# Decoder layer with gated MLPs, attention, short convolution and gated embedding projection

A Trainium2 kernel in Tile, and a series of changes to it. Each change is traced through the code, then its result is given.

The kernel keeps 1056 token columns as eight blocks `X[k]` and works on them in pieces of 384, 384 and 288 columns or in two chunks of 528; nearly every buffer is a fixed range of one arena, placed by `at`. An fp32 operand is split into a float32r high part (ScalarE) and a remainder (VectorE), and three TensorE products per operand pair accumulate in PSUM. Thirty-four projection weight units pass through two raw buffers, loaded by `pump_dma` and split by `split_one`, with the counters in `st` deciding how far loads and splits run ahead. `DownProj.run` walks sixteen weight blocks that alternate between `DWAT[0]` and `DWAT[1]`, visits all three pieces per block, and calls a hook during the second half. Tile generates the semaphores from the order of accesses in the code, so a range may be reused only when the code issues the old tile's last read before the new tile's first write.

## The inputs

The reference program's inputs, by name, type and shape:

~~~text
x_prompt: float32 [1, 1024, 1024]
x_sample: float32 [8, 4, 1024]
p_prompt: float32 [1, 1, 1024, 256]
p_sample: float32 [1, 8, 4, 256]
cache_k: float32 [1, 8, 128, 2, 64]
cache_v: float32 [1, 8, 128, 2, 64]
state_conv: float32 [1, 8, 2, 512]
rel_bias: float32 [32, 8]
g_ffn1: float32 [1, 1024]
w1_gate: float32 [1, 1024, 2816]
w1_up: float32 [1, 1024, 2816]
w1_down: float32 [1, 2816, 1024]
g_mix: float32 [1, 1024]
w_in: float32 [1, 1024, 2304]
q_norm: float32 [1, 64]
k_norm: float32 [1, 64]
sinks: float32 [1, 8]
w_conv: float32 [1, 3, 512]
w_out: float32 [1, 1024, 1024]
g_ffn2: float32 [1, 1024]
w2_gate: float32 [1, 1024, 2816]
w2_up: float32 [1, 1024, 2816]
w2_down: float32 [1, 2816, 1024]
g_ple: float32 [1, 1024]
w_ple_gate: float32 [1, 1024, 1024]
w_ple_proj: float32 [1, 256, 1024]
~~~

## The kernel

This version passes the check below. Parts that the changes do not touch are left out, as marked.

~~~python
from contextlib import ExitStack
import concourse.bass as bass
import concourse.tile as tile
from concourse import mybir
from concourse._compat import with_exitstack
F32 = mybir.dt.float32
F32R = mybir.dt.float32r
I32 = mybir.dt.int32
AF = mybir.ActivationFunctionType
ALU = mybir.AluOpType
AX = mybir.AxisListType
P = 128
D = 1024
KT = 8
SEQ = 1024
NS = 32
NT = 1056
NB = 8
FF = 22
EPS = 1e-6
NEG = -1e30
CS = [0, 384, 768]
CW = [384, 384, 288]
CT = [3, 3, 3]
HC = 528
HH = 264
LEAD = 3
HT = 11
TBL = 383
PITCH = 8 * TBL
G1, GM, G2, GP = 0, 8, 16, 24
WC = 32
GQ, GK = 44, 45
SK, SKS = 46, 54
BD = 56
BO = 64
NVEC = 66
HALF = [slice(0, 64), slice(64, 128)]
ARENA = 49152
OPAT = [
# ... lines 41 to 43 left out
WAT = {5: 31680, 4: 32704, 6: 33728, 7: 34752, 1: 37888, 2: 38912, 3: 39936}
WS = 40960
WRAW = 43008
GAT, NG = 46080, 3
THAT = 47664
HAT = [8448, 16896, 25344]
DWAT = [40960, 31680]
STAGE = [35904 + 384 * i for i in range(13)] + [45184 + 384 * i for i in range(9)]
XNAT = [
    [35904 + 768 * k for k in range(6)] + [45184, 45952],
    [8448 + 768 * k for k in range(8)],
    [16896 + 576 * k for k in range(8)],
]
UAT = [40960, 14848, 31680, 33728]
URAW = [43008, 44032]
SLOT = [21504 + 1056 * i for i in range(9)] + [46720, 47776]
WOUT2 = [21504 + 2048 * i for i in range(4)]
@with_exitstack
def tile_decoder_layer(
    ctx, tc, xT, peT, vecs, ident_d, table, onehot, w1gu, w1d, win, wout, w2gu, w2d, wpp, wpg,
    kcT, vc, stT, yT, kwpT, vwp, cvp, kwsT, vws, cvs,
):
    nc = tc.nc
    PS = bass.MemoryType.PSUM
    const = ctx.enter_context(tc.tile_pool(name="const", bufs=1))
    work = ctx.enter_context(tc.tile_pool(name="work", bufs=2))
    small = ctx.enter_context(tc.tile_pool(name="small", bufs=2))
    dram = ctx.enter_context(tc.tile_pool(name="dram", bufs=1, space=bass.MemoryType.DRAM))
    mm = ctx.enter_context(tc.tile_pool(name="mm", bufs=5, space=PS))
    sm = ctx.enter_context(tc.tile_pool(name="sm", bufs=3, space=PS))
    base = nc.sbuf_usable_end // 32 * 32 - 4 * ARENA
    placed = {}
    def at(name, o, n, dt=F32, rows=P):
        assert o + n <= ARENA
        key = (name, o, n)
        if key not in placed:
            placed[key] = nc.alloc_sbuf_tensor_at(f"{name}_a{o}", [P, n], dt, offset=base + 4 * o).ap()
        return placed[key][:rows]
    xr = at("x", 0, KT * NT).rearrange("p (k t) -> p k t", k=KT)
    X = [xr[:, k] for k in range(KT)]
    def slot(i, shape, dt, name):
        n = 1
        for s in shape[1:]:
            n *= s
        v = at(name, SLOT[i], n, dt)
        return v.rearrange("p (a b) -> p a b", b=shape[2]) if len(shape) == 3 else v.rearrange("p (a b c) -> p a b c", b=shape[2], c=shape[3]) if len(shape) == 4 else v
    def wtile(name, shape=None, dt=F32):
        return work.tile(shape or [P, HC], dt, name=name, tag="wk", bufs=6)
    def psb(pool=None):
        return (pool or mm).tile([P, 512], F32, name="ps", tag="ps")
# ... lines 94 to 97 left out
    def after(d, fn):
        queue.append((now[0] + d, seq[0], fn))
        seq[0] += 1
    def run_first():
        queue.sort(key=lambda q: q[:2])
        queue.pop(0)[2]()
    def need(flag):
        while flag not in flags:
            run_first()
    RAW, HL = 2, 4
    units, raws, parts = [], {}, {}
    st = {"dma": 0, "split": 0, "done": 0, "end": 0}
    def unit_at(i):
        return WOUT2[i - 22] if 22 <= i < 26 else UAT[(i - 26 if i > 25 else i) % 4]
    def pump_dma():
        while st["dma"] < st["end"] and st["dma"] < st["split"] + RAW:
            i = st["dma"]
            t = at("wraw", URAW[i % 2], 1024)
            nc.sync.dma_start(out=t, in_=units[i])
            raws[i] = t
            st["dma"] += 1
    def split_one():
        i = st["split"]
        pump_dma()
        raw = raws.pop(i)
        hi = at("whi", unit_at(i), 1024, F32R)
        lo = at("wlo", unit_at(i) + 1024, 1024, F32R)
        nc.scalar.copy(out=hi, in_=raw)
        nc.vector.tensor_tensor(out=lo, in0=raw, in1=hi.bitcast(F32), op=ALU.subtract)
        parts[i] = (hi, lo)
        st["split"] += 1
        pump_dma()
    def can_split():
        i = st["split"]
        room = st["done"] >= 18 if 22 <= i < 26 else i < st["done"] + HL
        return i < st["end"] and room
    def wget(i):
        while i not in parts:
            assert can_split(), (i, st)
            split_one()
        return parts[i]
    def wdone(i):
        assert i == st["done"], (i, st)
        parts.pop(i)
        st["done"] += 1
    def tick(split=True):
        now[0] += 1
        if split and can_split():
            split_one()
        while queue and min(queue)[0] <= now[0]:
            run_first()
    def drain():
        while queue:
            run_first()
    UNIT = {}
    def add_units(name, ap, n):
        UNIT[name] = len(units)
        for i in range(n):
            units.append(ap[i])
    add_units("win", win, 18)
    add_units("wout", wout, 8)
    add_units("wpg", wpg, 8)
    xin = xT.rearrange("p (k t) -> p k t", k=KT)
    xs_d = dram.tile([P, KT, NT], F32, name="xs_d")
    xm_d = dram.tile([P, KT, NT], F32, name="xm_d")
    hd = dram.tile([FF, P, NT], F32, name="hd")
    pp_d = dram.tile([P, KT, NT], F32, name="pp_d")
    vec = const.tile([P, NVEC], F32, name="vec")
    ident = const.tile([P, P], F32, name="ident")
    ones = const.tile([P, 1], F32, name="ones")
    nc.vector.memset(ones, 1.0)
    nc.scalar.dma_start(out=vec, in_=vecs)
    nc.scalar.dma_start(out=ident, in_=ident_d)
    warm = wtile("warm", shape=[P, P])
    nc.vector.memset(warm, 0.0)
    wps = psb(sm)
    for _ in range(12):
        nc.tensor.matmul(wps[:, :P], lhsT=warm, rhs=warm, start=True, stop=True)
    xnh, xnl = [None] * 3, [None] * 3
    accs = [None] * 3
    rbs = {}
    def rsqrt_chain(*parts):
        for ms, y, t in parts:
            nc.vector.tensor_scalar(
                out=y.bitcast(I32), in0=ms.bitcast(I32), scalar1=-0.5, scalar2=float(0x5F3759DF),
                op0=ALU.mult, op1=ALU.add,
            )
        for _ in range(3):
            for ms, y, t in parts:
                nc.vector.scalar_tensor_tensor(out=t, in0=y, scalar=-0.5, in1=y, op0=ALU.mult, op1=ALU.mult)
            for ms, y, t in parts:
                nc.vector.tensor_tensor(out=t, in0=t, in1=ms, op=ALU.mult)
            for ms, y, t in parts:
                nc.vector.scalar_tensor_tensor(out=y, in0=t, scalar=1.5, in1=y, op0=ALU.add, op1=ALU.mult)
    def small_chain(ms, y, n):
        rsqrt_chain((ms, y, small.tile([P, n], F32, name="nt", tag=f"nt{n}", bufs=1 if n > 6 else 2)))
    def tiles_of(c):
        return [(i, i * P, min(P, CW[c] - i * P)) for i in range(CT[c])]
    def cols(c):
        return slice(CS[c], CS[c] + CW[c])
    def square(c, k):
        W = CW[c]
        if k == 0:
            accs[c] = at("acc", SLOT[10] + CS[c], W)
            nc.scalar.activation(out=accs[c], in_=X[k][:, cols(c)], func=AF.Square)
        else:
            sq = wtile("sq")
            nc.scalar.activation(out=sq[:, :W], in_=X[k][:, cols(c)], func=AF.Square)
            nc.gpsimd.tensor_tensor(out=accs[c], in0=accs[c], in1=sq[:, :W], op=ALU.add)
    def xn_tiles(c):
        W = CW[c]
        xnh[c] = [at("xnh", o, W, F32R) for o in XNAT[c]]
        xnl[c] = [at("xnl", o + W, W, F32R) for o in XNAT[c]]
    def prep(c, k, g):
        if k == 0:
            xn_tiles(c)
        gc = vec[:, g + k:g + k + 1]
        nc.scalar.activation(out=xnh[c][k], in_=X[k][:, cols(c)], func=AF.Identity, scale=gc)
        nc.vector.scalar_tensor_tensor(out=xnl[c][k], in0=X[k][:, cols(c)], scalar=gc, in1=xnh[c][k].bitcast(F32), op0=ALU.mult, op1=ALU.subtract)
    def rb_of(name, s):
        if name not in rbs:
            rbs[name] = slot(s, [P, NT], F32, "rb")
        return rbs[name]
    def norm_r(c, name, s, d=2):
        W = CW[c]
        def stat():
            ps = psb(sm)
            nc.tensor.matmul(ps[:, :W], lhsT=ones.broadcast_to([P, P]), rhs=accs[c][:, :W], start=True, stop=True)
            ms = wtile("ms")
            t = wtile("nt")
            rb = rb_of(name, s)[:, CS[c]:CS[c] + W]
            with tc.high_priority(offset=1):
                nc.vector.tensor_scalar(out=ms[:, :W], in0=ps[:, :W], scalar1=1.0 / D, scalar2=EPS, op0=ALU.mult, op1=ALU.add)
                halves = [slice(0, W // 2), slice(W // 2, W)]
                rsqrt_chain(*[(ms[:, h], rb[:, h], t[:, h]) for h in halves])
            flags.add((name, c))
        after(d, stat)
    def rbc(name, c):
        need((name, c))
        return rbs[name][:, CS[c]:CS[c] + CW[c]]
    def mm_group(ps, W, pairs, before=None):
        n = len(pairs)
        for k, (wh, wl, xh, xl) in enumerate(pairs):
            nc.tensor.matmul(ps[:, :W], lhsT=wh, rhs=xh, start=(k == 0), stop=False)
            nc.tensor.matmul(ps[:, :W], lhsT=wl, rhs=xh, start=False, stop=False)
            nc.tensor.matmul(ps[:, :W], lhsT=wh, rhs=xl, start=False, stop=(k == n - 1))
    def proj(u, c, mid=None):
        wh, wl = wget(u)
        ps = psb()
        W = CW[c]
        pairs = [(wh[:, k * P:(k + 1) * P], wl[:, k * P:(k + 1) * P], xnh[c][k], xnl[c][k]) for k in range(KT)]
        mm_group(ps, W, pairs)
        return ps
    OPS = (1, 5, 2, 6, 7, 3, 4)
    def split(hi, lo, src, neg=False):
        if neg:
            nc.scalar.activation(out=hi, in_=src, func=AF.Identity, scale=-1.0)
            nc.vector.scalar_tensor_tensor(out=lo, in0=src, scalar=-1.0, in1=hi.bitcast(F32), op0=ALU.mult, op1=ALU.subtract)
        else:
            nc.scalar.copy(out=hi, in_=src)
            nc.vector.tensor_tensor(out=lo, in0=src, in1=hi.bitcast(F32), op=ALU.subtract)
    wn_ = [0]
    def wload(gu, j):
        r = []
        for i in range(4):
            t = at("wr", WRAW + 512 * (wn_[0] % 6), 512)
            wn_[0] += 1
            nc.sync.dma_start(out=t, in_=gu[j, i])
            r.append(t)
        return r
    def whl(base):
        return at("wh", base, 512, F32R), at("wl", base + 512, 512, F32R)
    class Weights:
        def __init__(self, gu, j):
            r = wload(gu, j)
            s = [at("ws", WS + 512 * i, 512) for i in range(4)]
            add = nc.gpsimd.tensor_tensor
            add(out=s[0], in0=r[2], in1=r[3], op=ALU.add)
            add(out=s[1], in0=s[0], in1=r[0], op=ALU.add)
            add(out=s[2], in0=r[0], in1=r[2], op=ALU.add)
            add(out=s[3], in0=s[1], in1=r[1], op=ALU.add)
            self.of = {1: r[0], 2: r[1], 3: s[3], 4: r[3], 5: s[0], 6: s[1], 7: s[2]}
            self.w = {}
        def split(self, o):
            self.w[o] = whl(WAT[o])
            split(self.w[o][0], self.w[o][1], self.of[o])
        def __getitem__(self, o):
            return self.w[o]
    def lead_weights(gu, j):
        r = wload(gu, j)
        places = [WAT[6], WAT[7], WAT[3], WS] if j % 2 else [WAT[1], WAT[2], WAT[5], WAT[4]]
        w = []
        for i in range(4):
            w.append(whl(places[i]))
            nc.scalar.copy(out=w[i][0], in_=r[i])
            nc.vector.tensor_tensor(out=w[i][1], in0=r[i], in1=w[i][0].bitcast(F32), op=ALU.subtract)
        return w
    def op_at(c, o):
        if c == 1 and o in (5, 6):
            k0 = 4 * (o - 5)
            return [[(k0 + 2 * part + kp) * NT for kp in range(2)] for part in range(2)]
        return [[OPAT[c][o] + 1056 * part + 528 * kp for kp in range(2)] for part in range(2)]
    def op_t(c, o, part, kp):
        return at(f"b{'hl'[part]}{o}_{c}", op_at(c, o)[part][kp], 2 * HH, F32R)
    def op_pair(c, o, part, kp):
        return op_t(c, o, part, kp).rearrange("p (k t) -> p k t", k=2)
    def op_k(c, o, part, k):
        return op_t(c, o, part, k // 2)[:, HH * (k % 2):HH * (k % 2 + 1)]
    class Quad:
        def __init__(self, w, c):
            self.w, self.ch, self.follow = w, c, None
        def product(self, o, ps, start):
            wh, wl = self.w[o]
            for k in range(4):
                ks = slice(k * P, (k + 1) * P)
                last = k == 3
                bh, bl = op_k(self.ch, o, 0, k), op_k(self.ch, o, 1, k)
                nc.tensor.matmul(ps[:, :HH], lhsT=wh[:, ks], rhs=bh, start=(start and k == 0), stop=False, skip_group_check=True)
                nc.tensor.matmul(ps[:, :HH], lhsT=wl[:, ks], rhs=bh, start=False, stop=False, skip_group_check=True)
                nc.tensor.matmul(ps[:, :HH], lhsT=wh[:, ks], rhs=bl, start=False, stop=last, skip_group_check=True)
        def step(self, o):
            if o == 1:
                self.b = psb()
            elif o == 5:
                self.c = psb()
            elif o == 2:
                self.a = psb()
            ps = self.b if o in (1, 6, 7, 4) else self.c if o in (5, 3) else self.a
            self.product(o, ps, o in (1, 5, 2))
            getattr(self, f"out{o}")()
            if self.follow:
                self.follow.split(o)
    def segment(q, p):
        for o, of in ((1, q), (5, q), (7, p), (2, q), (6, q), (3, p), (4, p)):
            if of:
                of.step(o)
    gn = [0]
    def g_tile():
        t = at("g", GAT + 528 * (gn[0] % NG), 528).rearrange("p (i t) -> p i t", i=2)
        gn[0] += 1
        return t
    tn = [0]
    def th_tile():
        t = at("th", THAT + HH * (tn[0] % 2), HH)
        tn[0] += 1
        return t
    class GateUp(Quad):
        def __init__(self, w, j, c):
            super().__init__(w, c)
            self.j = j
            self.g = g_tile()
# ... lines 349 to 353 left out
        def out1(self):
            nc.scalar.copy(out=self.g[:, 0], in_=self.b[:, :HH])
        def out5(self):
            pass
# ... lines 358 to 399 left out
    nrb = [None, None]
    def chunk(k, c):
        return X[k][:, c * HC:(c + 1) * HC]
    def n_square(c, k):
        e = k % 2
        if k == 0:
            nacc[c] = [None, None]
        if k < 2:
            nacc[c][e] = wtile("acc")
            nc.scalar.activation(out=nacc[c][e], in_=chunk(k, c), func=AF.Square)
        else:
            sq = wtile("sq")
            nc.scalar.activation(out=sq, in_=chunk(k, c), func=AF.Square)
            eng = nc.vector if e else nc.gpsimd
            eng.tensor_tensor(out=nacc[c][e], in0=nacc[c][e], in1=sq, op=ALU.add)
    def n_stat(c):
        acc = nacc[c]
        p2 = psb(sm)
        ms = small.tile([P, 2, 3], F32, name="nms", tag="nms")
        r = small.tile([P, 2, 3], F32, name="nr", tag="nr")
        nc.vector.memset(ms, 1.0)
        rows = [(0, P), (P, P), (2 * P, HH - 2 * P)]
        for h in range(2):
            for i, (o, n) in enumerate(rows):
                col = p2[:n, 3 * h + i:3 * h + i + 1]
                for e in range(2):
                    nc.tensor.matmul(col, lhsT=acc[e][:, h * HH + o:h * HH + o + n], rhs=ones, start=(e == 0), stop=(e == 1))
        p2v = p2[:, 0:6].rearrange("p (h i) -> p h i", h=2)
        n = rows[2][1]
        nc.vector.tensor_scalar(out=ms[:, :, 0:2], in0=p2v[:, :, 0:2], scalar1=1.0 / D, scalar2=EPS, op0=ALU.mult, op1=ALU.add)
        nc.vector.tensor_scalar(out=ms[:n, :, 2], in0=p2v[:n, :, 2], scalar1=1.0 / D, scalar2=EPS, op0=ALU.mult, op1=ALU.add)
        small_chain(ms.rearrange("p h i -> p (h i)"), r.rearrange("p h i -> p (h i)"), 6)
        rb = nrb[c] = wtile("rb")
        for h in range(2):
            p3 = psb(sm)
            for i, (o, n) in enumerate(rows):
                nc.tensor.matmul(p3[:, o:o + n], lhsT=r[:n, h, i:i + 1].broadcast_to([n, P]), rhs=ident[:n, :n], start=True, stop=True)
            nc.scalar.copy(out=rb[:, h * HH:(h + 1) * HH], in_=p3[:, :HH])
    def block(c, kk, h):
        o = c * HC + h * HH
        return xr[:, kk:kk + 2, o:o + HH]
    def split_op(c, o, kp, src, neg=False):
        split(op_pair(c, o, 0, kp), op_pair(c, o, 1, kp), src, neg)
    def n_y(c, kp, g, j):
        for i in range(2):
            kk = 2 * kp + i + 4 * j
            nc.vector.scalar_tensor_tensor(
                out=chunk(kk, c), in0=chunk(kk, c), scalar=vec[:, g + kk:g + kk + 1], in1=nrb[c], op0=ALU.mult, op1=ALU.mult,
            )
        for h in range(2):
            split_op(c, ((1, 0), (2, 3))[j][h], kp, block(c, 2 * kp + 4 * j, h))
# ... lines 451 to 465 left out
    def n_t4(c, kp):
        t = tmp3("nt4")
        nc.gpsimd.tensor_tensor(out=t, in0=tcell[c, kp], in1=block(c, 2 * kp + 4, 0), op=ALU.add)
        split_op(c, 4, kp, t, True)
    def chunk0_steps(g):
        return [lambda: n_stat(0)] + [lambda kp=kp, j=j: n_y(0, kp, g, j) for j in range(2) for kp in range(2)]
    def gate_up(gu, g, lw, steps, before_end):
        lead = {0: lw}
        bg = list(steps)
        def run(j, c, per=1):
            for _ in lead_group(lead[j], j, c, g_tile()):
                for _ in range(per):
                    if bg:
                        bg.pop(0)()
                now[0] += 1
        n1 = len(bg)
        lead[1] = lead_weights(gu, 1)
        run(0, 0, -(-n1 // 8))
        run(1, 0, -(-n1 // 8))
        while bg:
            bg.pop(0)()
        for kp in range(2):
            for f in (n_t5, n_t7, n_t6, n_t4):
                bg.append(lambda f=f, kp=kp: f(0, kp))
        for kp in range(2):
            bg.append(lambda kp=kp: n_t5(1, kp))
        run(0, 1)
        lead[2] = lead_weights(gu, 2)
        run(1, 1)
        run(2, 0)
        while bg:
            bg.pop(0)()
        run(2, 1)
        w = Weights(gu, LEAD)
        for o in OPS:
            w.split(o)
        for kp in range(2):
            for f in (n_t7, n_t6, n_t4):
                f(1, kp)
        prev = None
        for j in range(LEAD, FF):
            for c in range(2):
                q = GateUp(w, j, c)
                if c and j + 1 < FF:
                    q.follow = w = Weights(gu, j + 1)
                segment(q, prev)
                prev = q
                before_end(j, c)
        segment(None, prev)
    def h_hi(c, q):
        return at("hh", HAT[c] + 2 * q * CW[c], CW[c], F32R)
    def h_lo(c, q):
        return at("hl", HAT[c] + (2 * q + 1) * CW[c], CW[c], F32R)
    def h_raw(c, q):
        return at("hr", HAT[c] + (2 * q + 1) * CW[c], CW[c])
    def h_load(q, c, t):
        nc.sync.dma_start(out=t, in_=hd[q, :, CS[c]:CS[c] + CW[c]])
    def h_split(c, q, t):
        hi, lo = h_hi(c, q), h_lo(c, q)
        nc.scalar.copy(out=hi, in_=t)
        nc.vector.tensor_tensor(out=lo, in0=t, in1=hi.bitcast(F32), op=ALU.subtract)
    class DownProj:
        def __init__(self, dn, src, hook):
            self.dn, self.src, self.hook = dn, src, hook
            self.w = {}
            self.pre = {}
        def wload(self, i):
            half, m = divmod(i, KT)
            o = DWAT[i % 2]
            hi, lo = at("dwh", o, HT * P, F32R), at("dwl", o + HT * P, HT * P, F32R)
            raw = at("dwr", o + 2 * HT * P, HT * P)
            nc.sync.dma_start(out=raw, in_=self.dn[half, m])
            nc.scalar.copy(out=hi, in_=raw)
            nc.vector.tensor_tensor(out=lo, in0=raw, in1=hi.bitcast(F32), op=ALU.subtract)
            self.w[i] = (hi, lo)
        def early(self, j, c):
            if j == FF - 3 and c == 1:
                for q in range(10):
                    o = q * NT + HC if q < 8 else THAT + 2 * HH + 384 * (q - 8)
                    self.pre[q] = at("hr", o, CW[0])
                    h_load(q, 0, self.pre[q])
            if j == FF - 1 and c == 0:
                self.wload(0)
            if j == FF - 1 and c == 1:
                for q in range(10):
                    h_split(0, q, self.pre[q])
                h_load(10, 0, h_raw(0, 10))
                h_split(0, 10, h_raw(0, 10))
        def inplace(self, c):
            for q in range(HT):
                t = h_raw(c, q)
                h_load(q, c, t)
                h_split(c, q, t)
        def load_x(self, m):
            nc.sync.dma_start(out=X[m], in_=self.src[:, m])
        def stage(self, c):
            self.pre = {}
            for q in range(HT):
                t = at("hr", STAGE[q + (HT if c == 1 else 0)], CW[0])[:, :CW[c]]
                h_load(HT + q, c, t)
                self.pre[c, q] = t
        def staged(self, c):
            for q in range(HT):
                h_split(c, q, self.pre[c, q])
        def group(self, i, c):
            wh, wl = self.w[i]
            m = i % KT
            ps = psb()
            W = CW[c]
            pairs = [(wh[:, q * P:(q + 1) * P], wl[:, q * P:(q + 1) * P], h_hi(c, q), h_lo(c, q)) for q in range(HT)]
            mm_group(ps, W, pairs)
            x = X[m][:, cols(c)]
            nc.vector.scalar_tensor_tensor(out=x, in0=ps[:, :W], scalar=0.25, in1=x, op0=ALU.mult, op1=ALU.add)
            tick()
        def run(self):
            self.inplace(1)
            self.load_x(0)
            self.load_x(1)
            self.wload(1)
            self.inplace(2)
            for m in range(2, KT):
                self.load_x(m)
            pre = {}
            for i in range(2 * KT):
                for c in range(3):
                    self.group(i, c)
                    if i == KT - 1:
                        self.pre = pre[c]
                        self.staged(c)
                        if c == 0:
                            self.stage(2)
                            pre[2] = self.pre
                    if i >= KT:
                        self.hook(i - KT, c)
                if i + 2 < 2 * KT:
                    self.wload(i + 2)
                if i == 2:
                    for c in (0, 1):
                        self.stage(c)
                        pre[c] = self.pre
    tb_d = dram.tile([8, TBL], F32, name="tb_d")
    rep_d = dram.tile([P, PITCH], F32, name="rep_d")
    bs_d = dram.tile([P, 2, 132], F32, name="bs_d")
    def bias_table():
        tb = const.tile([33, 8], F32, name="tb")
        oh = wtile("oh", shape=[33, TBL])
        nc.gpsimd.dma_start(out=tb, in_=table)
        nc.gpsimd.dma_start(out=oh, in_=onehot)
        ps = psb(sm)
        nc.tensor.matmul(ps[:8, :TBL], lhsT=tb, rhs=oh, start=True, stop=True)
        t = wtile("tbv", shape=[8, TBL])
        nc.vector.tensor_copy(out=t, in_=ps[:8, :TBL])
        nc.gpsimd.dma_start(out=tb_d, in_=t)
        flat = tb_d.rearrange("h m -> (h m)")
        nc.gpsimd.dma_start(out=rep_d, in_=flat.unsqueeze(0).broadcast_to([P, PITCH]))
    pv = peT.rearrange("p (k t) -> p k t", k=2)
    PL = 14784
# ... lines 623 to 628 left out
    pout = [at("po", PL + 12480 + 528 * i, 528) for i in range(4)]
    def pe_load(raw, src, s):
        for k in range(2):
            nc.sync.dma_start(out=raw[k][:, s], in_=src(k)[:, s])
    def pe_split(raw, hi, lo, s):
        for k in range(2):
            nc.scalar.copy(out=hi[k][:, s], in_=raw[k][:, s])
            nc.vector.tensor_tensor(out=lo[k][:, s], in0=raw[k][:, s], in1=hi[k][:, s].bitcast(F32), op=ALU.subtract)
    pn = [0]
    def pe_group(m, c):
        o = pout[pn[0] % 4]
        pn[0] += 1
        for h in range(2):
            ps = psb()
            s = slice(c * HC + h * HH, c * HC + (h + 1) * HH)
            ms = slice(m * P, (m + 1) * P)
            for k in range(2):
                nc.tensor.matmul(ps[:, :HH], lhsT=qh[k][:, ms], rhs=ph[k][:, s], start=(k == 0), stop=False)
                nc.tensor.matmul(ps[:, :HH], lhsT=ql[k][:, ms], rhs=ph[k][:, s], start=False, stop=False)
                nc.tensor.matmul(ps[:, :HH], lhsT=qh[k][:, ms], rhs=pl[k][:, s], start=False, stop=(k == 1))
            if h:
                nc.scalar.copy(out=o[:, h * HH:(h + 1) * HH], in_=ps[:, :HH])
            else:
                nc.vector.tensor_copy(out=o[:, h * HH:(h + 1) * HH], in_=ps[:, :HH])
        nc.sync.dma_start(out=pp_d[:, m, c * HC:(c + 1) * HC], in_=o)
    wsrc = lambda k: wpp[k]
    psrc = lambda k: pv[:, k]
    s0, s1 = slice(0, 512), slice(512, 1024)
    t0_, t1_ = slice(0, HC), slice(HC, NT)
    pe_load(qraw, wsrc, s0)
    pe_load(praw, psrc, t0_)
    pe_split(qraw, qh, ql, s0)
    pe_split(praw, ph, pl, t0_)
    pe_load(praw, psrc, t1_)
    pe_load(qraw, wsrc, s1)
    for k in range(KT):
        nc.sync.dma_start(out=chunk(k, 0), in_=xin[:, k, 0:HC])
    for m in range(4):
        pe_group(m, 0)
    pe_split(praw, ph, pl, t1_)
    for m in range(4):
        pe_group(m, 1)
    pe_split(qraw, qh, ql, s1)
    for k in range(KT):
        n_square(0, k)
    lw1 = lead_weights(w1gu, 0)
    for k in range(KT):
        nc.sync.dma_start(out=chunk(k, 1), in_=xin[:, k, HC:NT])
    steps0 = chunk0_steps(G1)
    for m in range(4, 8):
        for c in range(2):
            pe_group(m, c)
            if m > 4 and steps0:
                steps0.pop(0)()
    while steps0:
        steps0.pop(0)()
    def chunk1_steps(g, squares):
        s = [lambda k=k: n_square(1, k) for k in range(KT)] if squares else []
        s.append(lambda: n_stat(1))
        return s + [lambda kp=kp, j=j: n_y(1, kp, g, j) for j in range(2) for kp in range(2)]
    def mid_hook(m, c):
        square(c, m)
        if c == 0:
            prep(0, m, GM)
        if c == 2:
            nc.sync.dma_start(out=xm_d[:, m], in_=X[m])
        if m == 6 and c == 2:
            st["end"] = 2
        if m == KT - 1:
            norm_r(c, "nm", 9, 4 if c < 2 else 2)
            if c:
                prep(c, m, GM)
            if c < 2:
                for k in range(KT - 1):
                    prep(c + 1, k, GM)
    dp = DownProj(w1d, xin, mid_hook)
    def at_end(j, c):
        if j == 8 and c == 1:
            bias_table()
        dp.early(j, c)
    gate_up(w1gu, G1, lw1, chunk1_steps(G1, True), at_end)
    dp.run()
    st["end"] = 26
    mix = [at("mix", KT * CS[c], KT * CW[c]).rearrange("p (k w) -> p k w", k=KT) for c in range(3)]
    U0 = UNIT["win"]
    ks = [slot(0, [P, 1056], F32R, "ks0"), slot(10, [P, 1056], F32R, "ks1")]
    kend = at("kend", 31520, 160)
    vtm = slot(1, [P, 8, P], F32, "vtm")
    vsm = at("vsm", 45056, P, rows=NS)
    bias = [slot(2 + kv, [P, 4, 256], F32, f"bias{kv}") for kv in range(2)]
    kct = slot(6, [P, 8, P], F32, "kct")
    vct = slot(8, [P, 8, P], F32, "vct")
    misc = at("misc", 31008, 512)
    bs = misc[:, 0:264].rearrange("p (k w) -> p k w", k=2)
    qs = misc[:, 264:392].rearrange("p (i t) -> p i t", t=NS)
    bn = misc[:, 392:456].rearrange("p (k b t) -> p k b t", k=2, t=4)
    sst = at("sst", 14592, 64).rearrange("p (i b s) -> p i b s", i=4, b=8)
    rep_f = rep_d.rearrange("q m -> (q m)")
    rows = rep_f[127:127 + 127 * (PITCH - 1)].rearrange("(q r) -> q r", r=PITCH - 1)
    lastrow = rep_f[127 + 127 * (PITCH - 1):]
    for h in range(8):
        o = h * TBL
        nc.gpsimd.dma_start(out=bias[h // 4][:127, h % 4], in_=rows[:, o:o + 256])
        nc.gpsimd.dma_start(out=bias[h // 4][127:128, h % 4], in_=lastrow[o:o + 256].unsqueeze(0))
        nc.gpsimd.dma_start(
            out=bs_d[(h % 4) * NS:(h % 4 + 1) * NS, h // 4].rearrange("(b t) k -> b t k", t=4),
            in_=rows[0:4, o:o + 132].unsqueeze(0).broadcast_to([8, 4, 132]),
        )
    nc.gpsimd.dma_start(out=bs, in_=bs_d)
    nc.gpsimd.dma_start(out=kct, in_=kcT.rearrange("p (b w) -> p b w", b=8))
    nc.gpsimd.dma_start(out=vct, in_=vc.rearrange("p (b w) -> p b w", b=8))
# ... lines 740 to 743 left out
    def k_evac(c, ps):
        W = CW[c]
# ... lines 746 to 749 left out
        def stat():
            p2 = psb(sm)
            ms = small.tile([P, 3, 2], F32, name="kms", tag="kms")
            r = small.tile([P, 3, 2], F32, name="kr", tag="kr")
            nc.vector.memset(ms, 1.0)
            for i, o, n in tiles_of(c):
                nc.tensor.matmul(p2[:n, 2 * i:2 * i + 2], lhsT=sq[:, o:o + n], rhs=bo, start=True, stop=True)
            nf = 3 if c < 2 else 2
            nc.vector.tensor_scalar(out=ms[:, :nf], in0=p2[:, :2 * nf].rearrange("p (i h) -> p i h", h=2), scalar1=1.0 / 64, scalar2=EPS, op0=ALU.mult, op1=ALU.add)
            if nf < 3:
                nc.vector.tensor_scalar(out=ms[:NS, 2], in0=p2[:NS, 4:6], scalar1=1.0 / 64, scalar2=EPS, op0=ALU.mult, op1=ALU.add)
            small_chain(ms.rearrange("p i h -> p (i h)"), r.rearrange("p i h -> p (i h)"), 6)
            def bc():
                p3 = psb(sm)
                for i, o, n in tiles_of(c):
                    for kv in range(2):
                        nc.tensor.matmul(p3[kv * 64:(kv + 1) * 64, o:o + n], lhsT=r[:n, i, kv:kv + 1].broadcast_to([n, 64]), rhs=ident[:n, :n], start=True, stop=True)
                nc.vector.scalar_tensor_tensor(out=kg[:, :W], in0=kg[:, :W], scalar=vec[:, GK:GK + 1], in1=p3[:, :W], op0=ALU.mult, op1=ALU.mult)
                sl = slice(CS[c], CS[c] + W)
                for kv in range(2):
                    own, other = HALF[kv], HALF[1 - kv]
                    nc.scalar.copy(out=ks[kv][own, sl], in_=kg[own, :W])
                    nc.vector.tensor_tensor(out=ks[kv][other, sl], in0=kg[own, :W], in1=ks[kv][own, sl].bitcast(F32), op=ALU.subtract)
                flags.add(("k", c))
                if c == 2:
                    nc.scalar.copy(out=kend, in_=kg[:, 128:288])
                    nc.sync.dma_start(out=kwpT, in_=kend[:, 0:P])
                    nc.sync.dma_start(out=kwsT[:, :, 124:128], in_=kend[:, P:].rearrange("p (b s) -> p b s", s=4))
            after(2, bc)
        after(2, stat)
    def v_evac(c, ps):
        W = CW[c]
# ... lines 782 to 799 left out
    def q_evac(i, c, ps):
        W = CW[c]
# ... lines 802 to 806 left out
        def stat():
            p2 = psb(sm)
            for t, o, n in tiles_of(c):
                nc.tensor.matmul(p2[:n, 2 * t:2 * t + 2], lhsT=sq[:, o:o + n], rhs=bo, start=True, stop=True)
            nf = 3 if c < 2 else 2
            nc.vector.tensor_scalar(out=msq[:, 3 * c:3 * c + nf, i], in0=p2[:, :2 * nf].rearrange("p (t h) -> p t h", h=2), scalar1=1.0 / 64, scalar2=EPS, op0=ALU.mult, op1=ALU.add)
            if nf < 3:
                nc.vector.tensor_scalar(out=msq[:NS, 8, i], in0=p2[:NS, 4:6], scalar1=1.0 / 64, scalar2=EPS, op0=ALU.mult, op1=ALU.add)
            flags.add(("q", i, c))
            if i == 3 and c == 2:
                rqf = rq.rearrange("p t i h -> p (t i h)")
                small_chain(msq.rearrange("p t i h -> p (t i h)"), rqf, 72)
                nc.vector.tensor_scalar(out=rqf, in0=rqf, scalar1=0.125, scalar2=None, op0=ALU.mult)
                after(1, q_sample)
# ... lines 821 to 834 left out
    def block_tasks(b):
# ... lines 836 to 839 left out
        S, PT, cell = [None, None], [None, None], {}
        def split():
            qh = slot(8, [P, 4, 2, P], F32R, "qh")
            ql = at("ql", 31008, 512, F32R).rearrange("p (i q) -> p i q", i=4)
            cell["q"] = qh, ql
            for kv in range(2):
                own, other = HALF[kv], HALF[1 - kv]
                q = mix[c][own, :, qo:qo + P][:, 0:4]
                nc.scalar.copy(out=qh[own, :, kv], in_=q)
                nc.scalar.copy(out=qh[other, :, kv], in_=q)
                nc.vector.tensor_tensor(out=ql[own], in0=q, in1=qh[own, :, kv].bitcast(F32), op=ALU.subtract)
# ... lines 851 to 871 left out
        def softmax(kv):
            s = S[kv]
            mx = small.tile([P, 4], F32, name="mx", tag="mx")
# ... lines 875 to 877 left out
            dm = small.tile([P, 4], F32, name="dm", tag="dm")
            nm = small.tile([P, 4], F32, name="nm", tag="nm")
            den = small.tile([P, 4], F32, name="den", tag="den")
# ... lines 881 to 906 left out
    def sample_tasks():
        S, PT = [None, None], [None, None]
        def scores(kv):
# ... lines 910 to 922 left out
            mx = small.tile([P, 1], F32, name="smx", tag="smx")
            dm = small.tile([P, 1], F32, name="sdm", tag="sdm")
            nm = small.tile([P, 1], F32, name="snm", tag="snm")
            den = small.tile([P, 1], F32, name="sden", tag="sden")
# ... lines 927 to 983 left out
    PERIOD = 3
# ... lines 985 to 999 left out
    def proj2(u, c):
        wh, wl = wget(u)
        ps = psb()
        W = CW[c]
# ... lines 1004 to 1011 left out
    def split_mix(c):
        W = CW[c]
        xn_tiles(c)
        def one(k0):
            for k in range(k0, k0 + 2):
                nc.scalar.copy(out=xnh[c][k], in_=mix[c][:, k])
                nc.vector.tensor_tensor(out=xnl[c][k], in0=mix[c][:, k], in1=xnh[c][k].bitcast(F32), op=ALU.subtract)
            if k0 + 2 < KT:
                after(1, lambda: one(k0 + 2))
            else:
                flags.add(("mx", c))
        def begin():
            for b in [3 * c, 3 * c + 1, 3 * c + 2]:
                while ("att", b) not in flags:
                    att.pop(0)[2]()
            one(0)
        after(1, begin)
    ucol = at("ucol", 35776, 72).rearrange("p (i n) -> p i n", i=4)
    for i in range(4):
# ... lines 1031 to 1033 left out
        for c in range(3):
            W = CW[c]
# ... lines 1036 to 1057 left out
            if c == 2:
                us = small.tile([P, 8, 6], F32, name="us", tag="us", bufs=1)
                ys = y[:, n:W].rearrange("p (b t) -> p b t", t=4)
                nc.gpsimd.tensor_copy(out=us[:, :, 0:2], in_=sst[:, i])
                nc.vector.tensor_tensor(out=us[:, :, 2:6], in0=ps[:, n:W].rearrange("p (b t) -> p b t", t=4), in1=cg[:, n:W].rearrange("p (b t) -> p b t", t=4), op=ALU.mult)
                nc.vector.tensor_scalar(out=ys, in0=us[:, :, 0:4], scalar1=w[0], scalar2=None, op0=ALU.mult)
                nc.vector.scalar_tensor_tensor(out=ys, in0=us[:, :, 1:5], scalar=w[1], in1=ys, op0=ALU.mult, op1=ALU.add)
                nc.vector.scalar_tensor_tensor(out=ys, in0=us[:, :, 2:6], scalar=w[2], in1=ys, op0=ALU.mult, op1=ALU.add)
                nc.gpsimd.tensor_copy(out=ucol[:, i, 0:2], in_=u[:, n:n + 2])
                nc.gpsimd.tensor_copy(out=ucol[:, i, 2:18].rearrange("p (b s) -> p b s", s=2), in_=us[:, :, 4:6])
            nc.gpsimd.tensor_tensor(out=y[:, :W], in0=y[:, :W], in1=rb, op=ALU.mult)
            carry = u
            tick(); half()
            ps = proj2(ub, c)
            if c == 2:
                wdone(ub)
            nc.vector.tensor_tensor(out=mix[c][:, 4 + i], in0=y[:, :W], in1=ps[:, :W], op=ALU.mult)
            tick(); half()
            if i == 3:
                split_mix(c)
    nc.sync.dma_start(out=cvp, in_=ucol[:, :, 0:2])
    nc.sync.dma_start(out=cvs, in_=ucol[:, :, 2:18])
    drain()
    for k in range(KT):
        nc.sync.dma_start(out=X[k], in_=xm_d[:, k])
    UO = UNIT["wout"]
    def out_group(m, c):
        need(("mx", c))
        ps = proj(UO + m, c)
        x = X[m][:, cols(c)]
        nc.vector.tensor_tensor(out=x, in0=x, in1=ps[:, :CW[c]], op=ALU.add)
    steps0 = chunk0_steps(G2)
    lw2 = None
    for c in range(3):
        for m in range(KT):
            out_group(m, c)
            if c == 2:
                wdone(UO + m)
            tick()
            if c == 1:
                n_square(0, m)
                nc.sync.dma_start(out=xs_d[:, m, 0:HC], in_=X[m][:, 0:HC])
            if c == 2:
                n_square(1, m)
                nc.sync.dma_start(out=xs_d[:, m, HC:NT], in_=X[m][:, HC:NT])
                if steps0:
                    steps0.pop(0)()
                if m == 4:
                    lw2 = lead_weights(w2gu, 0)
    drain()
    def ple_hook(m, c):
        square(c, m)
        if c == 0:
            prep(0, m, GP)
        if m == 6 and c == 2:
            st["end"] = 28
        if m == KT - 1:
            norm_r(c, "np", 9, 4 if c < 2 else 2)
            if c:
                prep(c, m, GP)
            if c < 2:
                for k in range(KT - 1):
                    prep(c + 1, k, GP)
    rbs.clear()
    dp = DownProj(w2d, xs_d, ple_hook)
    gate_up(w2gu, G2, lw2, chunk1_steps(G2, False), dp.early)
    dp.run()
    st["end"] = 34
    UG = UNIT["wpg"]
    pgate, pproj = {}, {}
    def ple_proj(m):
        pproj[m] = at("pp", SLOT[m % 6], NT)
        nc.sync.dma_start(out=pproj[m], in_=pp_d[:, m])
    def ple_gate(m, c):
        pgate[m, c] = proj(UG + m, c)
        tick()
    def ple(m, c):
        W = CW[c]
        psg = pgate.pop((m, c))
        th = wtile("pth")
        nc.vector.tensor_tensor(out=th[:, :W], in0=psg[:, :W], in1=rbc("np", c), op=ALU.mult)
        nc.scalar.activation(out=th[:, :W], in_=th[:, :W], func=AF.Tanh, scale=0.5)
        t = wtile("pt")
        nc.vector.scalar_tensor_tensor(out=t[:, :W], in0=th[:, :W], scalar=1.0, in1=pproj[m][:, cols(c)], op0=ALU.add, op1=ALU.mult)
        x = X[m][:, cols(c)]
        nc.vector.scalar_tensor_tensor(out=x, in0=t[:, :W], scalar=0.5, in1=x, op0=ALU.mult, op1=ALU.add)
        nc.sync.dma_start(out=yT[:, m * NT + CS[c]:m * NT + CS[c] + W], in_=x)
    for m in range(4):
        ple_proj(m)
# ... lines 1147 to 1176 left out
def kernel(**inputs):
# ... lines 1178 to 1192 left out
    vec[:, GQ] = np.tile(a["q_norm"][0], 2)
    vec[:, GK] = np.tile(a["k_norm"][0], 2)
# ... lines 1195 to 1206 left out
    def ffn_out(d):
        return a[d][0].reshape(2, HT, P, KT, P).transpose(0, 3, 2, 1, 4).reshape(2, KT, P, HT * P)
# ... lines 1209 to 1228 left out
    args = [nc.dram_tensor(n, v.shape, F32, kind="ExternalInput").ap() for n, v in arrays.items()]
    outs = [(P, KT * (SEQ + NS)), (P, P), (P, P), (P, 4, 2), (P, NB, P), (NB, P, P), (P, 4, 16)]
    args += [nc.dram_tensor(f"out_{i}_dram", s, F32, kind="ExternalOutput").ap() for i, s in enumerate(outs)]
# ... lines 1232 to 1247 left out
~~~

## The check

Each version is built for the chip and then run in the instruction-level simulator with its race detector on. The run must end, and the outputs must be finite and agree with the reference within bounds. A version can fail by a data race (a PSUM bank conflict among them), a semaphore race, a deadlock, NaN or inf, wrong values, a read of memory that it has not written, or a refusal by the build. The simulator fills memory that was never written with NaN and refuses most reads of bytes that still belong to an earlier tile. Tile gives a tile its slot at its first write; tiles of one tag take their slots in the order in which the code first writes them, while other ready work may be reordered; a deadlock over slots is found when the kernel is built.

## Change 1, to the kernel above

~~~diff
--- before.py
+++ after.py
@@ -54,8 +54,10 @@
     [8448 + 768 * k for k in range(8)],
     [16896 + 576 * k for k in range(8)],
 ]
-UAT = [40960, 14848, 31680, 33728]
-URAW = [43008, 44032]
+UAT = [40512, 14848, 31680, 33728]
+URAW = [42560, 43584]
+URAW2 = [6144, 7168]
+MIXAT = [0, 3072, 42560]
 SLOT = [21504 + 1056 * i for i in range(9)] + [46720, 47776]
 WOUT2 = [21504 + 2048 * i for i in range(4)]
 @with_exitstack
@@ -112,7 +114,7 @@
     def pump_dma():
         while st["dma"] < st["end"] and st["dma"] < st["split"] + RAW:
             i = st["dma"]
-            t = at("wraw", URAW[i % 2], 1024)
+            t = at("wraw", (URAW2 if 2 <= i < 26 else URAW)[i % 2], 1024)
             nc.sync.dma_start(out=t, in_=units[i])
             raws[i] = t
             st["dma"] += 1
@@ -714,7 +716,7 @@
     ks = [slot(0, [P, 1056], F32R, "ks0"), slot(10, [P, 1056], F32R, "ks1")]
     kend = at("kend", 31520, 160)
     vtm = slot(1, [P, 8, P], F32, "vtm")
-    vsm = at("vsm", 45056, P, rows=NS)
+    vsm = at("vsm", 44864, P, rows=NS)
     bias = [slot(2 + kv, [P, 4, 256], F32, f"bias{kv}") for kv in range(2)]
     kct = slot(6, [P, 8, P], F32, "kct")
     vct = slot(8, [P, 8, P], F32, "vct")
~~~

The change moves `UAT[0]`, `URAW` and `vsm`, loads units 2 to 25 through the new `URAW2`, and defines `MIXAT`, while `mix` keeps its offsets. Two things are to be checked: whether `UAT[0]` at 40512 stays clear of live `XNAT[0]` and `STAGE` tiles, and whether no raw load into `URAW2` overwrites live contents of `mix[2]` or the reloaded `X[5]` to `X[7]`.

`UAT[0]` spans 40512 to 42560. Six `XNAT[0]` tiles run from 35904 to 40512 and the other two start at 45184. `STAGE[12]` lies at 40512; it belongs to piece 1, and `staged(1)` reads it at `i` = 7, while the first split into `UAT[0]` comes from the `tick()` of `group(15, 0)`. This place is clear.

`mix[2]` spans 6144 to 8448, and `URAW2` covers 6144 to 8192. Once `st["end"]` is 26, the `pump_dma` at the end of `split_one` leaves two units loaded and unsplit, one of them even, until the units run out. As long as any of the 18 `win` units is open, `can_split` stays below `st["done"] + HL`, so this pair is waiting. `block_tasks` takes queries from `mix[c][own, :, qo:qo + P][:, 0:4]`, so the query projections of piece 2 fill 6144 to 7296. There are four query units, so at least two have an index of 2 or more, and their results land on an even unit's raw at 6144.

`nc.scalar.copy(out=hi, in_=raw)` then reads bytes that belong to `mix[2]`. The reload of `X[5]` to `X[7]` covers the same buffers, but comes later.

Verdict: it reads memory that it has not written, or goes out of bounds.

Result: the version read memory that it had not written, or went out of bounds.

~~~text
RuntimeError: Attempt to read data for sbuf tensor wraw_a6144_8052 (id: 429) accessed memory that's potentially conflicting with
  - mix_a6144_7952 (line 82, id: 410)
~~~

## Change 2, to the kernel above

~~~diff
--- before.py
+++ after.py
@@ -108,7 +108,7 @@
     units, raws, parts = [], {}, {}
     st = {"dma": 0, "split": 0, "done": 0, "end": 0}
     def unit_at(i):
-        return WOUT2[i - 22] if 22 <= i < 26 else UAT[(i - 26 if i > 25 else i) % 4]
+        return WOUT2[i - 22] if 22 <= i < 26 else UAT[i % 4]
     def pump_dma():
         while st["dma"] < st["end"] and st["dma"] < st["split"] + RAW:
             i = st["dma"]
@@ -159,7 +159,6 @@
     add_units("wpg", wpg, 8)
     xin = xT.rearrange("p (k t) -> p k t", k=KT)
     xs_d = dram.tile([P, KT, NT], F32, name="xs_d")
-    xm_d = dram.tile([P, KT, NT], F32, name="xm_d")
     hd = dram.tile([FF, P, NT], F32, name="hd")
     pp_d = dram.tile([P, KT, NT], F32, name="pp_d")
     vec = const.tile([P, NVEC], F32, name="vec")
@@ -267,22 +266,20 @@
         return r
     def whl(base):
         return at("wh", base, 512, F32R), at("wl", base + 512, 512, F32R)
-    class Weights:
-        def __init__(self, gu, j):
-            r = wload(gu, j)
-            s = [at("ws", WS + 512 * i, 512) for i in range(4)]
-            add = nc.gpsimd.tensor_tensor
-            add(out=s[0], in0=r[2], in1=r[3], op=ALU.add)
-            add(out=s[1], in0=s[0], in1=r[0], op=ALU.add)
-            add(out=s[2], in0=r[0], in1=r[2], op=ALU.add)
-            add(out=s[3], in0=s[1], in1=r[1], op=ALU.add)
-            self.of = {1: r[0], 2: r[1], 3: s[3], 4: r[3], 5: s[0], 6: s[1], 7: s[2]}
-            self.w = {}
-        def split(self, o):
-            self.w[o] = whl(WAT[o])
-            split(self.w[o][0], self.w[o][1], self.of[o])
-        def __getitem__(self, o):
-            return self.w[o]
+    def weights(gu, j):
+        r = wload(gu, j)
+        s = [at("ws", WS + 512 * i, 512) for i in range(4)]
+        add = nc.gpsimd.tensor_tensor
+        add(out=s[0], in0=r[2], in1=r[3], op=ALU.add)
+        add(out=s[1], in0=s[0], in1=r[0], op=ALU.add)
+        add(out=s[2], in0=r[0], in1=r[2], op=ALU.add)
+        add(out=s[3], in0=s[1], in1=r[1], op=ALU.add)
+        of = {1: r[0], 2: r[1], 3: s[3], 4: r[3], 5: s[0], 6: s[1], 7: s[2]}
+        w = {}
+        for o in OPS:
+            w[o] = whl(WAT[o])
+            split(w[o][0], w[o][1], of[o])
+        return w
     def lead_weights(gu, j):
         r = wload(gu, j)
         places = [WAT[6], WAT[7], WAT[3], WS] if j % 2 else [WAT[1], WAT[2], WAT[5], WAT[4]]
@@ -305,7 +302,7 @@
         return op_t(c, o, part, k // 2)[:, HH * (k % 2):HH * (k % 2 + 1)]
     class Quad:
         def __init__(self, w, c):
-            self.w, self.ch, self.follow = w, c, None
+            self.w, self.ch = w, c
         def product(self, o, ps, start):
             wh, wl = self.w[o]
             for k in range(4):
@@ -325,8 +322,6 @@
             ps = self.b if o in (1, 6, 7, 4) else self.c if o in (5, 3) else self.a
             self.product(o, ps, o in (1, 5, 2))
             getattr(self, f"out{o}")()
-            if self.follow:
-                self.follow.split(o)
     def segment(q, p):
         for o, of in ((1, q), (5, q), (7, p), (2, q), (6, q), (3, p), (4, p)):
             if of:
@@ -496,9 +491,7 @@
         while bg:
             bg.pop(0)()
         run(2, 1)
-        w = Weights(gu, LEAD)
-        for o in OPS:
-            w.split(o)
+        w = weights(gu, LEAD)
         for kp in range(2):
             for f in (n_t7, n_t6, n_t4):
                 f(1, kp)
@@ -506,11 +499,12 @@
         for j in range(LEAD, FF):
             for c in range(2):
                 q = GateUp(w, j, c)
-                if c and j + 1 < FF:
-                    q.follow = w = Weights(gu, j + 1)
                 segment(q, prev)
                 prev = q
+                if c == 0 and j + 1 < FF:
+                    wn = weights(gu, j + 1)
                 before_end(j, c)
+            w = wn
         segment(None, prev)
     def h_hi(c, q):
         return at("hh", HAT[c] + 2 * q * CW[c], CW[c], F32R)
@@ -691,15 +685,13 @@
         if c == 0:
             prep(0, m, GM)
         if c == 2:
-            nc.sync.dma_start(out=xm_d[:, m], in_=X[m])
+            nc.sync.dma_start(out=xs_d[:, m], in_=X[m])
         if m == 6 and c == 2:
             st["end"] = 2
         if m == KT - 1:
             norm_r(c, "nm", 9, 4 if c < 2 else 2)
-            if c:
-                prep(c, m, GM)
             if c < 2:
-                for k in range(KT - 1):
+                for k in range(KT):
                     prep(c + 1, k, GM)
     dp = DownProj(w1d, xin, mid_hook)
     def at_end(j, c):
@@ -1079,7 +1071,7 @@
     nc.sync.dma_start(out=cvs, in_=ucol[:, :, 2:18])
     drain()
     for k in range(KT):
-        nc.sync.dma_start(out=X[k], in_=xm_d[:, k])
+        nc.sync.dma_start(out=X[k], in_=xs_d[:, k])
     UO = UNIT["wout"]
     def out_group(m, c):
         need(("mx", c))
@@ -1113,10 +1105,8 @@
             st["end"] = 28
         if m == KT - 1:
             norm_r(c, "np", 9, 4 if c < 2 else 2)
-            if c:
-                prep(c, m, GP)
             if c < 2:
-                for k in range(KT - 1):
+                for k in range(KT):
                     prep(c + 1, k, GP)
     rbs.clear()
     dp = DownProj(w2d, xs_d, ple_hook)
~~~

The change builds each gate-up weight set at once in `weights`, after the first chunk's segment, replaces `xm_d` by `xs_d`, simplifies `unit_at`, and prepares all eight blocks of the next piece together. Two things are to be checked: whether the `WAT` tiles still hold block j's weights for every remaining product of block j, and whether `X[7]` is final when `prep(c + 1, 7, ...)` reads it.

`weights(gu, j + 1)` is issued at `c == 0`, when block j has run only products 1, 5, 2 and 6 of chunk 0. Products 7, 3 and 4 of that chunk and all seven of chunk 1 follow. `whl(WAT[o])` returns the same tensors for every block, so those products use the weights of j + 1. The values are wrong, though no read is refused.

`prep(c + 1, 7, ...)` runs in the hook after `group(15, c)`, ahead of `group(15, c + 1)`. It reads `X[7]` without its second half, in both hooks: a second fault of value.

`unit_at(26)` is now `UAT[26 % 4]`, that is 31680. `DWAT[1]` is also 31680, and its high part `dwh`, 31680 to 33088, holds the weights of `i` = 15. `ple_hook(6, 2)` raises `st["end"]` to 28, so the `tick()` inside `group(15, 0)` splits unit 26 and writes `whi` at 31680. `group(15, 1)` then reads `dwh` there, from bytes that belong to `whi`. This stops the run before any output can be compared.

Verdict: it reads memory that it has not written, or goes out of bounds.

Result: the version read memory that it had not written, or went out of bounds.

~~~text
RuntimeError: Attempt to read data for sbuf tensor dwh_a31680_5843 (id: 272) accessed memory that's potentially conflicting with
  - whi_a31680_8053 (line 80, id: 429)
~~~

## Change 3, to the kernel above

~~~diff
--- before.py
+++ after.py
@@ -54,8 +54,10 @@
     [8448 + 768 * k for k in range(8)],
     [16896 + 576 * k for k in range(8)],
 ]
-UAT = [40960, 14848, 31680, 33728]
-URAW = [43008, 44032]
+UAT = [40512, 14848, 31680, 33728]
+URAW = [42560, 43584]
+URAW2 = [6144, 7168]
+MIXAT = [0, 3072, 42560]
 SLOT = [21504 + 1056 * i for i in range(9)] + [46720, 47776]
 WOUT2 = [21504 + 2048 * i for i in range(4)]
 @with_exitstack
~~~

The change moves `UAT[0]` and both `URAW` buffers down by 448 elements and defines `URAW2` and `MIXAT`, which nothing reads yet. Two things are to be checked: whether `UAT[0]` at 40512 overlaps no `XNAT[0]` or `STAGE` tile still in use, and whether the `URAW` loads at 42560 and 43584 start only after `DownProj` is done with the `DWAT[0]` weights there.

`UAT[0]` now spans 40512 to 42560. The first six `XNAT[0]` tiles take 768 elements each from 35904 and end at exactly 40512; the last two start at 45184. Of the `STAGE` tiles only index 12, at 40512 to 40896, reaches in. `stage` gives indices 0 to 10 to pieces 0 and 2 and 11 to 21 to piece 1, so index 12 is piece 1's, read by `staged(1)` at `i` = 7. Units 0 and 26 are split no earlier than `i` = 15, and `WAT[3]`, which ends at 40960, is used only inside `gate_up`, while no unit is open, so the range is free.

`URAW` spans 42560 to 44608, inside `DWAT[0]`, 40960 to 45184. Even `i` use `DWAT[0]`; the last is 14, and `wload(i + 2)` issues nothing for 16. The hook raises `st["end"]` after `group(14, 2)`, whose own `tick()` has already passed. The first `pump_dma` is thus in the `tick()` of `group(15, 0)`, after every product that reads `DWAT[0]`.

`UAT[0]` ends where `URAW[0]` begins, and `URAW[1]` ends below `vsm` at 45056. The two new lists are read nowhere.

Verdict: it passes the check.

Result: the version passed the check.

## Change 4, to the kernel above

~~~diff
--- before.py
+++ after.py
@@ -714,7 +714,7 @@
     ks = [slot(0, [P, 1056], F32R, "ks0"), slot(10, [P, 1056], F32R, "ks1")]
     kend = at("kend", 31520, 160)
     vtm = slot(1, [P, 8, P], F32, "vtm")
-    vsm = at("vsm", 45056, P, rows=NS)
+    vsm = at("vsm", 44864, P, rows=NS)
     bias = [slot(2 + kv, [P, 4, 256], F32, f"bias{kv}") for kv in range(2)]
     kct = slot(6, [P, 8, P], F32, "kct")
     vct = slot(8, [P, 8, P], F32, "vct")
~~~

The change moves `vsm` from 45056 to 44864 and leaves `URAW`, whose second buffer spans 44032 to 45056, where it was. Two things are to be checked: whether the write of `vsm` never lands on a raw unit in `URAW[1]` that is still to be split, and whether no later odd unit is loaded over `vsm` before its last reader.

`vsm` now covers 44864 to 44992 on 32 partitions, and `URAW[1]` covers 44032 to 45056, so `vsm` lies over elements 832 to 959 of every odd raw unit. `pump_dma` runs again at the end of each `split_one` and loads up to `st["split"] + RAW`, with `RAW` = 2. Once `st["end"]` is 26, each split therefore leaves two units loaded and unsplit, one of them odd, until the units run out. While any of the 18 `win` units is open, `can_split` admits a unit only below `st["done"] + 4`, so at most 21 units are split and this pair exists. The values of the sample tokens come out of a `win` projection, through `v_evac`, so their write to `vsm` lands on the odd raw that waits there. Its `split_one` then reads all 1024 elements with `nc.scalar.copy(out=hi, in_=raw)`, and 128 of them belong to `vsm`.

The other direction is no better. Later odd units may be loaded into 44032 to 45056 while sample attention still needs `vsm`. The split of the odd unit reads first and is refused; on a chip its weights would be damaged.

Verdict: it reads memory that it has not written, or goes out of bounds.

Result: the version read memory that it had not written, or went out of bounds.

~~~text
RuntimeError: Attempt to read data for sbuf tensor wraw_a44032_7794 (id: 368) accessed memory that's potentially conflicting with
  - vsm_a44864_7957 (line 80, id: 415)
~~~
